# A change to a kernel

A Trainium2 kernel in Tile. Each change is traced through the code before it is run; then its result is given, and at the end why.

## The inputs

From the reference program:

~~~python
D_MODEL = 1024
BATCH = 1
SEQ = 256
DEPTH = 1
ATT_Q_HEADS = 8
ATT_KV_HEADS = 2
ATT_HEAD_DIM = 64
WINDOW = 128
ATT_BLOCK = 128
GLA_HEADS = 4
GLA_DK = 64
GLA_DV = 128
GLA_GATE_RANK = 16
GLA_GATE_NORMALIZER = 16.0
GLA_CHUNK = 64
N_EXPERTS = 32
TOP_K = 4
D_EXPERT = 1024
SWIGLU_LIMIT = 7.0
SWIGLU_ALPHA = 1.702
MOE_BLOCK = 128
NORM_EPS = 1e-6
ATT_WIDTH = ATT_Q_HEADS * ATT_HEAD_DIM
ATT_KV_WIDTH = ATT_KV_HEADS * ATT_HEAD_DIM
GLA_K_WIDTH = GLA_HEADS * GLA_DK
GLA_V_WIDTH = GLA_HEADS * GLA_DV
MIX_WIDTH = ATT_WIDTH + GLA_V_WIDTH
IN_SPLITS = (ATT_WIDTH, ATT_KV_WIDTH, ATT_KV_WIDTH, GLA_K_WIDTH, GLA_K_WIDTH, GLA_V_WIDTH, GLA_V_WIDTH, GLA_GATE_RANK)
IN_WIDTH = 2 * ATT_WIDTH + 2 * ATT_KV_WIDTH + 2 * GLA_K_WIDTH + 2 * GLA_V_WIDTH + GLA_GATE_RANK - ATT_WIDTH
HEAD_DIM = 64
NSA_HEADS = 4
NSA_W = NSA_HEADS * HEAD_DIM
NSA_CMP_LEN = 32
NSA_CMP_STRIDE = 16
NSA_CMP_HIDDEN = 256
NSA_SEL_BLOCK = 64
NSA_TOPN = 16
NSA_WINDOW = 512
MOBA_HEADS = 4
BIG = 1e9
def setup_inputs(seed=0):
    out = dict(first_inputs(seed))
    for name, value in second_inputs(seed + 1).items():
        if name != "x":
            out[name + "_2"] = value
    for name, value in third_inputs(seed + 2).items():
        if name != "x":
            out[name + "_3"] = value
    return out
def setup_inputs(seed=0):
    import zlib
    import numpy as np
    out = dict(_drawn_inputs(seed))
    spreads = {}
    factors = {'g_post_mix': 2.821,
     'g_post_ffn': 5.619,
     'sinks': 3.042,
     'b_mlp1': 4.62,
     'b_mlp2': 5.574,
     'c_3': 8.0,
     'w_ada_3': 8.0,
     'b_ada_3': 8.0,
     'norm1_3': 8.0,
     'norm2_3': 8.0,
     'w_in_3': 8.0,
     'w_ret_o_3': 8.0,
     'q_norm_3': 8.0,
     'kv_norm_3': 8.0,
     'w_uq_3': 8.0,
     'w_ukv_3': 8.0,
     'w_mla_o_3': 8.0,
     'w_out_3': 8.0,
     'w_grp_3': 8.0,
     'b_grp_3': 64.0,
     'w_exp_3': 8.0,
     'b_exp_3': 64.0,
     'w1_3': 8.0,
     'w3_3': 8.0,
     'w2_3': 8.0,
     'final_norm_3': 7.933}
    for name, (base, spread) in spreads.items():
        noise = np.random.default_rng([zlib.crc32(name.encode()), seed]).standard_normal(out[name].shape)
        drawn = base * np.exp(spread * noise) if base else spread * noise
        out[name] = __import__('jax').numpy.asarray(drawn.astype(out[name].dtype))
    for name, factor in factors.items():
        out[name] = (out[name] * factor).astype(out[name].dtype)
    return out
~~~

## The kernel

This version passes the check below. Parts that the changes do not touch are left out, as marked.

~~~python
import itertools
import math
from contextlib import ExitStack, contextmanager
import numpy as np
import concourse.bass as bass
import concourse.tile as tile
from concourse import mybir
F32 = mybir.dt.float32
F32R = mybir.dt.float32r
I32 = mybir.dt.int32
U32 = mybir.dt.uint32
AF = mybir.ActivationFunctionType
# ... lines 13 to 18 left out
P = 128
T = 256
D = 1024
KD = 8
# ... lines 23 to 25 left out
class Kern:
    def __init__(self, ctx, tc, a):
# ... lines 28 to 31 left out
        self.ring.add(ctx.enter_context(tc.tile_pool(name="ring", bufs=RING)), RING)
# ... lines 33 to 36 left out
        self.ada = ctx.enter_context(tc.tile_pool(name="ada", bufs=2))
# ... lines 38 to 48 left out
        self.iota_p = self.cload("iota_p", [P, 1], pool)
        self.iota_32 = self.cload("iota_32", [P, 1], pool)
        self.before = self.cload("before", [P, P], pool)
# ... lines 52 to 55 left out
    def banks(self, **tags):
# ... lines 57 to 77 left out
    def cload(self, name, shape, pool=None, eng=None):
# ... lines 79 to 87 left out
    def bank(self, use="x"):
        return self.ps[use].tile([P, 512], F32, tag="b", name="bank")
# ... lines 90 to 106 left out
    def wraw(self, src):
        if self.early:
            shape, w, _ = self.early.pop(0)
# ... lines 110 to 112 left out
    def wstream(self, src, nk, between=None, eng=None):
        if self.early:
            shape, w, done = self.early.pop(0)
# ... lines 116 to 134 left out
class Cycle:
    def __init__(self):
        self.pools, self.n, self.limit = [], 0, None
    def add(self, pool, bufs, turn=False):
# ... lines 139 to 147 left out
    def next(self):
        self.n += 1
        return self.pools[self.n % (self.limit or len(self.pools))]
# ... lines 151 to 162 left out
    K, N = w.shape
# ... lines 164 to 203 left out
    parts = [p if isinstance(p, tuple) else (1, p) for p in parts]
# ... lines 205 to 210 left out
class Ada:
    def __init__(self, K, c, w, b, pool=None):
        nc = K.nc
        pool = pool or K.const
        self.K, self.w = K, w
# ... lines 216 to 221 left out
    def tile(self, n, pe, wv=None):
        K, nc = self.K, self.K.nc
        wv = (K.wtile(K.a[self.w][n]) if wv is None else wv).rearrange("p (k n) -> p k n", k=KD)
        terms, ps = [], None
        if pe:
            ps = K.bank()[0:1, :256]
            for k in range(pe):
                nc.tensor.matmul(ps, self.c[:, k:k + 1], wv[:, k], start=k == 0, stop=k == pe - 1)
        if pe < KD:
            acc = self.pool.tile([P, 256], F32, tag="acc", name="acc")
            nc.vector.tensor_scalar(acc, wv[:, pe], self.c[:, pe:pe + 1], None, op0=ALU.mult)
            for k in range(pe + 1, KD):
                nc.vector.scalar_tensor_tensor(acc, wv[:, k], self.c[:, k:k + 1], acc, op0=ALU.mult, op1=ALU.add)
            terms.append((acc, K.ones[:, 0:1]))
        return n, terms, ps
# ... lines 237 to 239 left out
        K, nc = self.K, self.K.nc
# ... lines 241 to 246 left out
        ps = K.bank()
# ... lines 248 to 250 left out
        for _ in range(6):
# ... lines 252 to 254 left out
    def part(self, i):
        return self.mod[:, 8 * i:8 * i + 8]
    def tiles(self, ns, pe=lambda n: 0):
# ... lines 258 to 265 left out
    def steps(self, parts, pe=lambda n: 0):
        return self.tiles([4 * i + n for i in parts for n in range(4)], pe)
class Fill:
    def __init__(self, ad, ns):
        self.ad, self.ns, self.next, self.done = ad, ns, 0, 0
        self.w, self.ps, self.acc = [], [], []
# ... lines 272 to 274 left out
        K = self.ad.K
        for _ in range(min(m, KD * len(self.ns) - self.next)):
# ... lines 277 to 281 left out
    def copy(self):
        for i in range(len(self.acc), self.next // KD):
            acc = self.ad.pool.tile([P, 256], F32, tag="acc", name="acc")[0:1]
            self.ad.K.nc.scalar.copy(acc, self.ps[i])
            self.acc.append(acc)
# ... lines 287 to 292 left out
    ps = K.bank()[:, :T]
# ... lines 294 to 296 left out
def fold(K, sq, nk):
# ... lines 298 to 304 left out
    ps = rstd_sum(K, sq, nk)
# ... lines 306 to 309 left out
def mm_fm(K, out, w, j, x, first=True, last=True):
# ... lines 311 to 325 left out
def mm_tm(K, out, w, c, x, t, k0=0, first=True, last=True):
# ... lines 327 to 335 left out
        K.nc.tensor.matmul(out, lhsT(k), rhs(k), start=k == 0, stop=k == KD - 1)
def square_rows(K, pool, x, nk=KD):
    sq = pool.tile([P, nk, T], F32, tag="sq", name="sq")
    for k in range(0, nk, 2):
        K.nc.scalar.activation(out=sq[:, k:k + 2], in_=x[:, k:k + 2], func=AF.Square)
    return sq
def to_split(K, pool, x, shape, tag, step=2):
# ... lines 343 to 350 left out
class Sums:
    def __init__(self, K, pool, keep=None, tag="lat"):
        self.K = K
# ... lines 354 to 357 left out
        self.ps = [self.K.bank("u" if "u" in self.K.ps else "x")[:, 0:1] for _ in range(2)]
# ... lines 359 to 368 left out
    def rstd(self, eps=1e-6):
        K, nc = self.K, self.K.nc
        for t in range(2):
            nc.scalar.activation(out=self.r[:, t:t + 1], in_=self.ps[t], func=AF.Sqrt, scale=1.0 / D, bias=K.eps(eps))
        nc.vector.reciprocal(self.r, self.r)
    def rows(self):
        K = self.K
        ps = K.bank()[:, :T]
# ... lines 377 to 381 left out
    def __init__(self, K, pool, x, scale, shift, r, split=True, keep=False):
        self.K, self.pool, self.x, self.scale, self.shift, self.r, self.split = K, pool, x, scale, shift, r, split
# ... lines 384 to 401 left out
def norm_mod(K, pool, x, scale, shift, eps=1e-6, split=True):
    n = NormMod(K, pool, x, scale, shift, rstd_rows(K, pool, square_rows(K, pool, x), KD, D, eps), split)
# ... lines 404 to 407 left out
def transpose_to(K, out, x, n=P):
    K.nc.tensor.transpose(out, x, K.ident[:n, :n])
def mix1(K, ad, bm, also, then, man):
# ... lines 411 to 413 left out
    with ExitStack() as cs:
        pool = cs.enter_context(tc.tile_pool(name="m1", bufs=1))
        tmp = cs.enter_context(tc.tile_pool(name="m1t", bufs=2))
        with tc.manual_schedule(engines=MANUAL):
            next(mods)
# ... lines 419 to 421 left out
            fold(K, sq, KD)
            next(mods)
            ps = rstd_sum(K, sq, 2)
            next(mods)
            r = pool.tile([P, T], F32, name="rstd")
            nc.scalar.activation(out=r, in_=ps, func=AF.Sqrt, scale=1.0 / D, bias=K.eps(1e-6))
            nc.vector.reciprocal(r, r)
            next(mods)
            next(mods)
            A = K.const.tile([P, KD], F32, name="A1")
            nc.vector.scalar_tensor_tensor(A, ad.part(1), 1.0, g[:, 0:8], op0=ALU.add, op1=ALU.mult)
            norm = NormMod(K, pool, x, A, ad.part(0), r, keep=True)
            for k in range(KD):
                if k % 3 == 0:
                    next(mods)
# ... lines 437 to 452 left out
        b1 = K.const.tile([2 * E1, D], F32, name="b1")
# ... lines 454 to 456 left out
        rp = K.ada.tile([P, T], F32, tag="acc", name="route1_p")[:, :99]
        nc.gpsimd.dma_start(out=rp, in_=a["route1_p"])
# ... lines 459 to 467 left out
        def decays():
# ... lines 469 to 473 left out
            nc.scalar.copy(gaT, ps[:16, :T])
# ... lines 475 to 499 left out
        def attention():
# ... lines 501 to 510 left out
            nc.scalar.copy(akT, ps[:, :T])
# ... lines 512 to 514 left out
            nc.scalar.copy(av, ps[:, :T].rearrange("p (t n) -> p t n", t=2))
# ... lines 516 to 521 left out
            for t in (1, 0):
# ... lines 523 to 528 left out
                for jj in range(2):
                    ps = [K.bank().rearrange("p (j s) -> p j s", j=2) for _ in range(2)]
# ... lines 531 to 573 left out
            atts.append(to_split(K, pool, att, [P, 4, T], "att"))
        def linear():
# ... lines 576 to 588 left out
            for n in range(2):
# ... lines 590 to 593 left out
                nc.scalar.copy(v[:, :, 256 * n:256 * n + 256], ps)
# ... lines 595 to 601 left out
            ps = [K.bank()[:, :256].rearrange("p (q c i) -> p q c i", q=2, c=2) for _ in range(2)]
# ... lines 603 to 617 left out
            for c in range(3):
# ... lines 619 to 624 left out
                st = pool.tile([P, 2, P], F32, tag=("bsum", "up", "gaT")[c], name=f"state{c}")
                for q in range(2):
                    nc.vector.scalar_tensor_tensor(st[:, q], S[c][:, q], ex[2][:, q, 64 * c + 63:64 * c + 64], ps[:, q],
                                                   op0=ALU.mult, op1=ALU.add)
                S.append(st)
# ... lines 630 to 635 left out
            on = pool.tile([P, 2, 4, P], F32, name="on")
            junk = pool.tile([P, P], F32, name="junk")
            inter = [K.bank().rearrange("p (t q n) -> p t q n", t=2, q=2) for _ in range(2)]
# ... lines 639 to 645 left out
            for u in range(2):
                nc.scalar.copy(on[:, :, u::2], inter[u])
# ... lines 648 to 675 left out
            ogs.append(to_split(K, pool, og, [P, 4, T], "h"))
        att = attention()
        next(att)
        next(att)
        decays()
        weave(att, linear(), ad.steps((2, 4)), also)
        yb = [[K.bank() for _ in range(2)] for _ in range(2)]
        def output():
            for half, xs in enumerate((atts[0], ogs[0])):
# ... lines 685 to 693 left out
        nc.vector.scalar_tensor_tensor(A2, ad.part(4), 1.0, g[:, 16:24], op0=ALU.add, op1=ALU.mult)
        res = Residual(K, pool, yb)
        res.gain(ad.part(2), g[:, 8:16])
# ... lines 697 to 716 left out
        fill.copy()
    return x, A2, g, sums, wr, rp, b1, fill
class Residual:
    def __init__(self, K, pool, y, eps=1e-6):
        self.K, self.y, self.eps = K, y, eps
        self.ss = pool.tile([P, 2, 2], F32, tag="yss", name="yss")
    def square(self, t, n, junk):
        self.K.nc.scalar.activation(out=junk, in_=self.y[t][n], func=AF.Square, accum_out=self.ss[:, t, n:n + 1])
    def squares(self, pool, root=False):
        for t in range(2):
            for n in range(2):
                self.square(t, n, pool.tile([P, 2, 512], F32, tag="us", bufs=1, name="junk")[:, n])
                if root and n + t == 0:
                    self.K.nc.scalar.activation(out=pool.tile([P, 1], F32, name="root"), in_=self.ss[:, 0, 0:1], func=AF.Sqrt)
    def norm(self, pool):
        K, nc, ss = self.K, self.K.nc, self.ss
        rs = pool.tile([P, 2], F32, tag="yrs", name="yrs")
        yn = self.yn = pool.tile([P, 2, D], F32, tag="hf", name="yn")
        nc.vector.tensor_add(rs, ss[:, :, 0], ss[:, :, 1])
        nc.scalar.activation(out=rs, in_=rs, func=AF.Sqrt, scale=1.0 / D, bias=K.eps(self.eps))
# ... lines 737 to 747 left out
    def columns(self):
        self.ps = []
        for k in range(0, KD, 2):
            ps = self.K.bank().rearrange("p (k t) -> p k t", k=2)
            for j in range(2):
                for t in range(2):
                    transpose_to(self.K, ps[:, j, 128 * t:128 * t + 128], self.yn[:, t, 128 * (k + j):128 * (k + j) + 128])
            self.ps.append(ps)
    def add(self, x, k):
        for j in range(2):
# ... lines 758 to 768 stand in the diff
    f = lambda n: np.asarray(i[n])
    o["w_router"] = np.ascontiguousarray(f("w_router")[0].reshape(KD, P, E1).transpose(1, 0, 2)).reshape(P, KD * E1)
    key = E1 - 1 - np.arange(E1) + np.where(np.arange(E1) == 0, 1 << 16, 0)
# ... lines 772 to 778 stand in the diff
    o["w_mlp1"] = np.ascontiguousarray(w.transpose(0, 4, 1, 3, 2, 6, 5)).reshape(E1 * 8, P, 2048)
    b = f("b_mlp1")[0].reshape(E1, 2, 512, 2)
    o["b_mlp1"] = np.ascontiguousarray(b.transpose(1, 0, 3, 2)).reshape(2 * E1, D)
    w = f("w_mlp2")[0].reshape(E1, 4, 2, P, D)
    o["w_mlp2"] = np.ascontiguousarray(w.transpose(0, 1, 3, 2, 4)).reshape(E1 * 4, P, 2048)
    o["b_mlp2"] = np.ascontiguousarray(f("b_mlp2")[0])
    return o
def consts2():
    o = {}
    o["iota"] = np.tile(np.arange(P, dtype=np.float32), (P, 1))
    o["iota_p"] = np.arange(P, dtype=np.float32).reshape(P, 1)
    o["iota_32"] = (np.arange(P) % 32).astype(np.float32).reshape(P, 1)
    o["before"] = np.triu(np.ones((P, P), np.float32), 1)
    o["fold64"] = np.tile(np.eye(64, dtype=np.float32), (2, 1))
    o["iota64"] = (np.arange(P) % 64).astype(np.float32).reshape(P, 1)
    o["sel32"] = np.tile(np.eye(32, dtype=np.float32), (4, 1))
    return o
class Best:
    def __init__(self, K, pool, logits, n, k, room=None):
        nc = K.nc
        self.K, self.pool, self.n, self.k = K, pool, n, k
# ... lines 800 to 806 left out
        self.oh = pool.tile([P, 2, k, n], F32, name="toph") if room is None else room
# ... lines 808 to 831 left out
class Logits:
    def __init__(self, K, pool, w, b):
        self.K, self.pool, self.w, self.b, self.n = K, pool, w, b, w.shape[-1]
        self.ps = K.bank()[:self.n, :T]
# ... lines 836 to 839 left out
        self.K.nc.scalar.activation(out=self.lT, in_=self.ps, func=AF.Identity, bias=self.b)
    def rows(self):
        K, nc, n = self.K, self.K.nc, self.n
        lg = self.pool.tile([P, 2, n], F32, name="lg")
        ps = K.bank()[:, :2 * n].rearrange("p (t n) -> p t n", t=2)
# ... lines 845 to 854 left out
class Routes:
    def __init__(self, K, pool, mask, n, between=lambda: None):
        nc = K.nc
        self.K, self.n = K, n
        ps = K.bank()
# ... lines 860 to 869 left out
        self.count = pool.tile([1, n], F32, name="count")
        nc.vector.tensor_copy(self.count, ps[0:1, 64:64 + n])
    def rest(self, pool, gd, cap):
        K, nc, n = self.K, self.K.nc, self.n
        self.gd = gd
        ps = K.bank()
# ... lines 876 to 878 left out
        if cap:
            self.gp = pool.tile([P, 2, n, 2], F32R, name="gp")
            nc.scalar.copy(self.gp[:, :, :, 0], gd)
            nc.vector.tensor_tensor(self.gp[:, :, :, 1], gd, self.gp[:, :, :, 0].bitcast(F32), op=ALU.subtract)
            self.check(pool, float(cap))
        self.rankT = pool.tile([n, T], F32R, name="rankT")
        self.gateT = pool.tile([n, T], F32, name="gateT")
        nc.scalar.copy(self.rankT, ps[:n, :T])
        nc.scalar.copy(self.gateT, ps[:n, T:])
    def check(self, pool, cap):
        nc = self.K.nc
        top = pool.tile([1, 1], F32, name="topc")
        if not isinstance(cap, float):
            nc.vector.tensor_tensor(self.count, self.count, cap, op=ALU.subtract)
            cap = 0.0
        nc.vector.reduce_max(top, self.count, axis=AX.X)
        nc.vector.tensor_scalar(top, top, cap, None, op0=ALU.is_gt)
        self.over = pool.tile([1, 1], I32, name="over")
        nc.vector.tensor_copy(self.over, top)
def halves(K, pool):
    K.fold = K.cload("fold64", [P, 64], pool)
    K.iota64 = K.cload("iota64", [P, 1], pool)
class Tokens:
    def __init__(self, K, pool, hT):
        self.K, self.hT, self.ps = K, hT, {}
        self.h = pool.tile([P, 2, D], F32R, name="tokh")
        self.l = pool.tile([P, 2, D], F32R, name="tokl")
    def rows(self, q):
        n, t = q // 2, q % 2
        ps = self.ps[q] = self.K.bank()
        for k in range(4):
            transpose_to(self.K, ps[:, 128 * k:128 * k + 128], self.hT[:, 4 * n + k, 128 * t:128 * t + 128])
    def h_of(self, q):
        t, c = q % 2, slice(512 * (q // 2), 512 * (q // 2) + 512)
        self.K.nc.scalar.copy(self.h[:, t, c], self.ps[q])
# ... lines 914 to 925 left out
class Order:
    def __init__(self, K, pool, key):
        n = E1
# ... lines 929 to 935 left out
        self.cap = pool.tile([P, n], F32, name="caprow")
        self.b1 = pool.tile([P, 16, n], F32, name="b1cols")
        self.key = key
    def keep(self, mask):
        for t in range(2):
            self.nc.gpsimd.tensor_copy(self.mask[:, t], mask[:, t:t + 1].broadcast_to([P, 4, E1]))
    def make(self, K, tmp, R, b1):
        nc, n = K.nc, E1
        mask = self.mask.rearrange("p t q n -> p t (q n)")
        ps = K.bank()
# ... lines 946 to 950 left out
        nc.vector.scalar_tensor_tensor(k, ps[:, :n + 1], float(E1), self.key, op0=ALU.mult, op1=ALU.add)
        gt = tmp.tile([P, n], F32, bufs=1, name="ogt")
        nc.vector.tensor_scalar(gt, k[:, :n], k[:, n:n + 1], None, op0=ALU.is_gt)
        pos = tmp.tile([P, 1], F32, bufs=1, name="opos")
        nc.vector.reduce_sum(pos, gt, axis=AX.X)
        nc.vector.tensor_scalar(self.perm, K.iota[:, :n], pos, None, op0=ALU.is_equal)
# ... lines 957 to 959 left out
        ps = K.bank()
        nc.tensor.matmul(ps[0:1, :n], K.iota_p[:n], perm, start=True, stop=True)
        nc.vector.tensor_copy(self.ids, ps[0:1, :n])
        ps = K.bank()
        rankT = R.rankT.bitcast(F32)
        for t in range(2):
            s = slice(128 * t, 128 * t + 128)
            nc.tensor.matmul(ps[:, n * t:n * t + n], rankT[:, s], perm, start=True, stop=True)
            nc.tensor.matmul(ps[:, 64 + n * t:64 + n * t + n], R.gateT[:, s], perm, start=True, stop=True)
        nc.tensor.matmul(ps[:n, 256:512], perm, rankT, start=True, stop=True)
        nc.vector.tensor_copy(self.both.rearrange("p a t n -> p (a t n)"), ps[:, :4 * n])
# ... lines 971 to 978 stand in the diff
        nc.vector.tensor_copy(self.cap, ps[:, :n])
        R.check(self.pool, self.cap[0:1])
    def expert(self, place):
        return self.nc.values_load(self.ids[0:1, place:place + 1], engines=(mybir.EngineType.SP,), min_val=0, max_val=E1 - 1)
def bias_columns(K, b1, sel, out):
    n = sel.shape[-1]
    for half in range(2):
        r = slice(E1 * half, E1 * half + E1)
        ps = K.bank()[:, :8 * n].rearrange("p (j n) -> p j n", j=8)
        for j in range(8):
            K.nc.tensor.matmul(ps[:, j], b1[r, 128 * j:128 * j + 128], sel[r], start=True, stop=True)
        K.nc.scalar.copy(out[:, 8 * half:8 * half + 8], ps)
class Pick:
    def __init__(self, K, R, places):
        self.rank = [[R.rank[:, t, p:p + 1] for p in places] for t in range(2)]
        self.R, self.places = R, places
        self.sel = [K.sel[:E1, p:p + 1] for p in places]
        self.base = 0
# ... lines 997 to 1000 left out
class PickAt(Pick):
    def __init__(self, K, pool, R, ctr, base, cap=None):
# ... lines 1003 to 1012 left out
        if cap is not None:
            nc.vector.tensor_tensor(t2[:, 0], cap, oh, op=ALU.mult)
            nc.vector.reduce_sum(off, t2[:, 0], axis=AX.X)
        nc.vector.tensor_scalar_add(off, off, float(base))
# ... lines 1017 to 1022 left out
        nc.vector.tensor_scalar(sel, K.iota_32, ctr, None, op0=ALU.is_equal)
# ... lines 1024 to 1026 left out
        self.R, self.base = R, off
    def gate(self, e):
        return self.gates
def gather(K, pool, pk, tok, caps, out):
    nc = K.nc
    C = sum(caps)
    at = [sum(caps[:e]) for e in range(len(caps))]
    oh = pool.tile([P, 2, GATHER], F32R, tag="oh", bufs=1, name="oh")
    for t in range(2):
        for e, cap in enumerate(caps):
# ... lines 1037 to 1039 left out
    st = pool.tile([P, 4, T], F32R, tag="st", name="st")
    out += [(xg[:, :, o:o + cap], gs[:, e:e + 1], st[:, e]) for e, (o, cap) in enumerate(zip(at, caps))]
    yield
    was = None
    for k in range(KD):
        ps = K.bank()[:, :C]
# ... lines 1046 to 1049 left out
        if was:
            nc.scalar.copy(*was)
        was = xg[:, k, :C], ps
        yield
    nc.scalar.copy(*was)
    ps = K.bank()
    for e, (o, cap) in enumerate(zip(at, caps)):
# ... lines 1057 to 1060 left out
    yield
    nc.vector.tensor_copy(gs[:, :len(caps)], ps[:, :len(caps)])
    for e0 in range(0, len(caps), 2):
        some = list(enumerate(caps))[e0:e0 + 2]
        pb = K.bank().rearrange("p (e t) -> p e t", t=T)
        for e, _ in some:
# ... lines 1067 to 1098 stand in the diff
        ids = {0: 0}
        def tile_of(name, per, e, n):
            p = places[e]
            if p and p not in ids:
                ids[p] = order.expert(p)
            return row(a[name], ids[p] * per + n) if p else a[name][n]
        chains = []
        def advance():
            for c in list(chains):
                if next(c, c) is c:
# ... lines 1109 to 1116 left out
        K.ring.add(cs.enter_context(tc.tile_pool(name="morering", bufs=EXTRA)), EXTRA)
        with tc.tile_pool(name="m2p", bufs=1) as pool:
            order = Order(K, rt, rp[:, 1:34])
            b2 = K.cload("b_mlp2", [E1, D], rt)
            norm = NormMod(K, pool, x, A2, sh2, sums.rows(), split=False)
            fill.go(2)
            lg = Logits(K, pool, wr, rp[:E1, 0:1])
# ... lines 1124 to 1131 left out
            fill.copy()
# ... lines 1133 to 1140 left out
            best = Best(K, rt, lg, E1, 4, wr.rearrange("p (t k) n -> p t k n", t=2))
            tok.h_of(0)
            tok.h_of(1)
            R = Routes(K, rt, best.mask, E1, lambda: tok.l_of(0))
# ... lines 1145 to 1149 left out
        with ExitStack() as c2:
            pool = c2.enter_context(tc.tile_pool(name="m2", bufs=2))
            got = [[] for _ in GROUPS]
            def pick(g, R):
                places = GROUPS[g]
                return gather(K, pool, Pick(K, R, places), tok, [CAPS[p] for p in places], got[g])
            side = [pick(0, R)]
            def step(n=1):
                for _ in range(n):
                    while side and next(side[0], side) is side:
# ... lines 1160 to 1167 left out
            fill.copy()
            fill.columns()
            banks.close()
            c2.enter_context(K.banks(u=2, y=2, t=2, x=2))
# ... lines 1172 to 1181 left out
            for e in range(E1 + 1):
# ... lines 1183 to 1185 left out
                if e < E1:
                    g = group[e]
                    xe, gs, st = got[g][GROUPS[g].index(places[e])]
                    new = ex[e] = Expert1(K, pool, xe, gs, order.b1[:, :, places[e]], CAPS[places[e]], advance,
                                          lambda n, e=e: take("w_mlp1", 8, e, n), lambda n, e=e: take("w_mlp2", 4, e, n))
                    new.st = st
                    if e and last[e] and e + 1 < E1:
                        side.append(pick(g + 1, order))
                    if e == 1:
                        side.append(start())
                    for q in range(4):
                        new.up(0, (q,))
                        if e == q == 0:
                            R.rest(rt, best.dense(rt, best.softmax()), None)
                            made = order.make(K, rt, R, b1)
                            next(made)
# ... lines 1202 to 1205 left out
                    chains.append(new.act(0))
                else:
                    flush()
                    rest = [old.w2(2), old.w2(3)]
# ... lines 1210 to 1212 left out
                if old:
                    for q in (2, 3):
                        old.down(q, rest[q - 2] if e == E1 else None)
                    if e == E1:
                        for i in range(2):
                            K.presplit(i, KD)
                    chains.append(old.rows())
                if e < E1:
# ... lines 1221 to 1224 left out
                if old:
                    if e < E1 and last[e - 1]:
# ... lines 1227 to 1229 left out
                    side.append(scatter(K, out, old.st, *old.y))
                step()
                if e < E1:
# ... lines 1233 to 1237 left out
                    chains.append(new.act(1))
# ... lines 1239 to 1248 left out
        banks.enter_context(K.banks(x=8))
        overflow1(K, R, order.cap, b1, tok, out, res)
        with tc.tile_pool(name="m2e", bufs=1) as pool:
            res.norm(pool)
            res.columns()
    return res
class Expert1:
# ... lines 1256 to 1280 stand in the diff
        self.acting.add(half)
# ... lines 1282 to 1300 stand in the diff
            self.acting.discard(half)
        return steps()
    def down(self, q, w=None):
        K = self.K
        w = self.w2(q) if w is None else w
# ... lines 1306 to 1319 stand in the diff
                                               op1=ALU.subtract)
            yield
            self.rowed = False
        return steps()
def swiglu(K, pool, u, b, a, cap):
    nc = K.nc
    g, s, l = (pool.tile([P, 4 * WIDE], F32, tag=n, bufs=1, name=n)[:, :4 * cap].rearrange("p (c s) -> p c s", c=4)
               for n in ("sg", "ss", "sl"))
    for o, ps, v in ((g, u[0], b[0]), (l, u[1], b[1])):
# ... lines 1329 to 1336 left out
    nc.vector.scalar_tensor_tensor(a, l, 1.0, g, op0=ALU.add, op1=ALU.mult)
def overflow1(K, R, cap, b1, tok, out, res):
    nc, tc, a = K.nc, K.tc, K.a
    rv = nc.values_load(R.over[0:1, 0:1], min_val=0, max_val=1)
    with tc.If(rv > 0):
        with tc.tile_pool(name="ov1", bufs=1) as pool, ExitStack() as cs, K.own(cs, 1, 0):
# ... lines 1343 to 1349 stand in the diff
                    x, gs, st = got[0]
                    b = pool.tile([P, 16, 1], F32, tag="ovb", name="ovb")
                    bias_columns(K, b1, pk.expert.bitcast(F32), b)
                    chain = []
                    def advance():
                        if chain:
                            weave(chain.pop())
                    ex = Expert1(K, pool, x, gs, b[:, :, 0], WIDE, advance,
# ... lines 1358 to 1365 left out
                    weave(scatter(K, out, st, *ex.y))
# ... lines 1367 to 1371 left out
def rel_bucket_table():
    n = np.maximum(255 - np.arange(384), 0)
    nf = np.maximum(n, 1).astype(np.float32)
    large = 16 + (np.log(nf / np.float32(16)) / np.float32(math.log(8.0)) * np.float32(16)).astype(np.int32)
    return np.where(n < 16, n, np.minimum(large, 31))
def host3(i):
# ... lines 1378 to 1401 left out
    o["w_out2"] = np.ascontiguousarray(f("w_out")[0].reshape(4, 2, P, D).transpose(0, 2, 1, 3)).reshape(4, P, 2048)
    o["ln2"] = np.concatenate([cols(f(n)[0]) for n in ("ln1_g", "ln1_b", "ln2_g", "ln2_b")], 1)
    o["w_ff1"] = lay(f("w_ff1")[0], 256)
    o["w_ff2"] = np.ascontiguousarray(f("w_ff2")[0].reshape(16, 2, P, D).transpose(0, 2, 1, 3)).reshape(16, P, 2048)
    o["rel"] = np.ascontiguousarray(f("rel_bias").T)
    return o
def consts3():
# ... lines 1409 to 1411 left out
    o["buckets"] = ((np.arange(32)[:, None] == b[None, :]) & (dist >= 0)).astype(np.float32)
    o["future"] = np.tile(np.where(dist >= 0, 0.0, NEG).astype(np.float32), (8, 1))
    o["flip"] = np.ascontiguousarray(np.eye(P, dtype=np.float32)[::-1])
    L = [128, 64, 32, 16, 8, 4, 2, 1]
    t = np.arange(T)
    o["seg"] = np.concatenate([np.tile((t % n != 0).astype(np.float32), (P, 1)) for n in L[1:]], 1)
# ... lines 1418 to 1421 left out
def bias_maps(K, tmp, keep):
# ... lines 1423 to 1430 left out
    ps = K.bank()
# ... lines 1432 to 1436 left out
    def load(h):
# ... lines 1438 to 1441 left out
        rows.append(r)
    load(0)
    load(2)
    for _ in range(3):
        yield
    for h in range(0, 8, 2):
        ps = K.bank()
# ... lines 1449 to 1455 left out
class Attend:
    def __init__(self, K, pool, tmp):
        self.K, self.pool, self.tmp = K, pool, tmp
    def probs(self, q, k, bias, out, gate=None):
        K, nc, tmp = self.K, self.K.nc, self.tmp
        nh = 2 * len(q)
        sv = {}
        for t in (1, 0):
# ... lines 1464 to 1467 left out
            ps = [K.bank().rearrange("p (c s) -> p c s", c=2) for _ in range(2)]
# ... lines 1469 to 1482 left out
            if gate is not None:
# ... lines 1484 to 1491 left out
        for n in range(nh):
# ... lines 1493 to 1498 left out
            out.append(pn)
# ... lines 1500 to 1502 left out
def mixers2(K, x, res, bias, mixed, pool, tmp, output):
# ... lines 1504 to 1511 left out
    for k in range(0, KD, 2):
        c = slice(k, k + 2)
        res.add(x, k)
        nc.scalar.copy(xs.h[:, c], x[:, c])
        nc.vector.tensor_tensor(xs.l[:, c], x[:, c], xs.h[:, c].bitcast(F32), op=ALU.subtract)
    pair = [P, 2, T]
    def put(k0, src, n=2):
        s = slice(k0, k0 + n)
        nc.scalar.copy(mixed.h[:, s], src)
        nc.vector.tensor_tensor(mixed.l[:, s], src, mixed.h[:, s].bitcast(F32), op=ALU.subtract)
    def proj(n):
        parts = K.wstream(a["w_in2"][n], KD)
        ps = K.bank().rearrange("p (c t) -> p c t", c=2)
# ... lines 1525 to 1528 left out
        parts = K.wstream(a["w_in2"][n], KD)
        ps = K.bank().rearrange("p (t n) -> p t n", t=2)
# ... lines 1531 to 1533 left out
    def kept(ps, name, scale=1.0):
# ... lines 1535 to 1554 left out
    at = Attend(K, pool, tmp)
    wbias = lambda h0: (lambda n, S: bias[:, h0 + n, 256 - S:])
    def values(po, n, terms):
        o = po[64 * (n % 2):64 * (n % 2) + 64, n // 2]
        for i, (v, p) in enumerate(terms):
# ... lines 1560 to 1565 left out
    def hgrn():
# ... lines 1567 to 1585 left out
        for l, n in enumerate((128, 64, 32, 16, 8, 4, 2, 1, 0)):
# ... lines 1587 to 1612 left out
            for t in range(1 if n == 128 else 2):
                ts = slice(128, 256) if n == 128 else slice(128 * t, 128 * t + 128)
                ss = slice(0, 128) if n == 128 else ts
                ps = [K.bank()[:, :256].rearrange("p (c t) -> p c t", c=2) for _ in range(2)]
# ... lines 1617 to 1648 left out
        ps = K.bank().rearrange("p (c t) -> p c t", c=2)
# ... lines 1650 to 1658 left out
    def compress():
        kvps = proj(2)
        blks = []
        for v in range(2):
# ... lines 1663 to 1665 left out
            nc.scalar.copy(kv[:, :T], kvps[:, v])
# ... lines 1667 to 1676 left out
            nc.scalar.copy(two[:, :, 0], blk)
            nc.vector.tensor_tensor(two[:, :, 1], blk, two[:, :, 0].bitcast(F32), op=ALU.subtract)
            blks.append(two.rearrange("p l h n -> p l (h n)"))
        yield
        hid = [pool.tile([P, 2, 15], F32, name=f"hid{v}") for v in range(2)]
        for v in range(2):
# ... lines 1683 to 1691 left out
            nc.scalar.copy(h, ps)
# ... lines 1693 to 1701 left out
        ps = K.bank()
# ... lines 1703 to 1705 left out
        ps = K.bank()
# ... lines 1707 to 1709 left out
    def nsa():
# ... lines 1711 to 1720 left out
        for t, S in ((0, 7), (1, 15)):
# ... lines 1722 to 1724 left out
            ps = [K.bank() for _ in range(2)]
# ... lines 1726 to 1788 left out
        ps = K.bank().rearrange("p (c t) -> p c t", c=2)
# ... lines 1790 to 1805 left out
        ps = K.bank().rearrange("p (c t) -> p c t", c=2)
# ... lines 1807 to 1814 left out
    for _ in gated():
        next(cv)
    weave(nsa(), compress(), hgrn(), cv, moba())
def mix2(K, x, res, bias, ad, man):
    nc, tc, a = K.nc, K.tc, K.a
    ada = ad.steps((1, 0, 4, 3))
    with ExitStack() as cs:
# ... lines 1822 to 1835 left out
        with tc.tile_pool(name="n1", bufs=1) as pool, tc.tile_pool(name="n1t", bufs=2) as tmp:
# ... lines 1837 to 1839 left out
        tmp = cs.enter_context(tc.tile_pool(name="n2t", bufs=2))
# ... lines 1841 to 1913 left out
        late.append(ad.tile(9, KD))
# ... lines 1915 to 1933 left out
class LayerNorm:
    def __init__(self, K, pool, x, xn, yb, g, b):
        self.K, self.x, self.xn, self.yb, self.g, self.b = K, x, xn, yb, g, b
        self.st = pool.tile([P, 2, 2, 6], F32, name="lnst")
# ... lines 1938 to 1940 left out
        K, nc, xn, mv = self.K, self.K.nc, self.xn, self.mv
# ... lines 1942 to 1956 left out
        nc, x, g, b, ps = self.K.nc, self.x, self.g, self.b, self.ps[k // 2]
# ... lines 1958 to 2013 left out
def mix3(K, x, sums, ad, late, g, early, man):
# ... lines 2015 to 2018 left out
    rest = ad.tiles((10, 11))
    with ExitStack() as cs:
        pool = cs.enter_context(tc.tile_pool(name="p3", bufs=1))
        tmp = cs.enter_context(tc.tile_pool(name="p3t", bufs=2))
# ... lines 2023 to 2050 left out
        ps = proj(1)
# ... lines 2052 to 2091 left out
        parts = K.wstream(a["w_ukv"][0], 2)
# ... lines 2093 to 2098 left out
        parts = K.wstream(a["w_ukv"][1], 2)
# ... lines 2100 to 2105 left out
        def attention():
            for c in range(0, KD, 4):
# ... lines 2108 to 2136 left out
                for q in range(2):
                    po = K.bank().rearrange("p (c t) -> p c t", c=2)
                    pn = []
                    for n in (2 * q, 2 * q + 1):
# ... lines 2141 to 2144 left out
                        pn.append(tmp.tile([P, 384], F32, tag="pn", name="pn"))
# ... lines 2146 to 2177 left out
        def head(hd):
# ... lines 2179 to 2190 left out
            st = tmp.tile([P, 384], F32, tag="pn", name="st")
# ... lines 2192 to 2211 left out
            if not yr:
                yr.append(Split(pool.tile([P, KD, T], F32R, tag="qn", name="yrh"), pool.tile([P, KD, T], F32R, name="yrl")))
# ... lines 2214 to 2252 left out
        was = None
# ... lines 2254 to 2258 left out
        for n in range(4):
# ... lines 2260 to 2265 left out
            was = n, ps
# ... lines 2267 to 2273 left out
def moe3(K, x, r, A2, sh2, g2, wr, br, fin, ad, ex, banks, man):
    nc, tc, a = K.nc, K.tc, K.a
    with ExitStack() as cs:
# ... lines 2277 to 2307 left out
        with ExitStack() as c3:
# ... lines 2309 to 2339 left out
            for e in range(33):
# ... lines 2341 to 2373 left out
                if prev:
# ... lines 2375 to 2379 left out
                    if n % 2:
                        _, gs, st = got[n // 4]
# ... lines 2382 to 2401 left out
        with K.banks(x=8):
# ... lines 2403 to 2412 left out
        self.K, self.pool = K, pool
# ... lines 2414 to 2428 left out
        nc, pool, K = self.K.nc, self.pool, self.K
# ... lines 2430 to 2445 left out
def gather3(K, pool, R, tok, e0, out):
    nc = K.nc
    ne, cap = 4, CAP3
# ... lines 2449 to 2457 left out
    st = pool.tile([P, 2, T], F32R, tag="st", name="st")
# ... lines 2459 to 2461 left out
        ps = K.bank().rearrange("p (h e s) -> p h e s", h=2, e=ne)
# ... lines 2463 to 2469 left out
    ps = K.bank()
# ... lines 2471 to 2481 left out
    nc.vector.tensor_scalar(st, pb, K.iota64, None, op0=ALU.is_equal)
class Expert3:
    def __init__(self, K, pool, xg, y, w13, w2):
        self.K, self.pool, self.xg, self.y, self.w13, self.w2 = K, pool, xg, y, w13, w2
# ... lines 2486 to 2489 left out
        K, nc = self.K, self.K.nc
# ... lines 2491 to 2500 left out
    def keep(self):
        self.us = self.pool.tile([P, 512], F32, tag="us", name="us")
        self.K.nc.scalar.copy(self.us, self.u)
    def fold(self):
        K, nc = self.K, self.K.nc
        self.ps = K.bank()[:, :256].rearrange("p (c s) -> p c s", c=4)
# ... lines 2507 to 2509 left out
        nc, ps = self.K.nc, self.ps
# ... lines 2511 to 2514 left out
        K, nc = self.K, self.K.nc
# ... lines 2516 to 2519 left out
def scatter3(K, pool, add, gs, st, y, n):
    nc = K.nc
    yl = pool.tile([P, D], F32R, tag="yl", bufs=1, name="yl")[:n]
    yh = pool.tile([P, D], F32R, tag="yh", bufs=1, name="yh")[:n]
# ... lines 2524 to 2528 left out
    was = None
    for k in range(0, KD, 2):
        ps = K.bank().rearrange("p (k t) -> p k t", k=2)
# ... lines 2532 to 2537 left out
        was = k, ps
        yield
    add(*was)
def overflow3(K, R, tok, x, g2, sums):
    nc, tc, a = K.nc, K.tc, K.a
    rv = nc.values_load(R.over[0:1, 0:1], min_val=0, max_val=1)
    with tc.If(rv > 0):
        with tc.tile_pool(name="ov3", bufs=1) as pool:
# ... lines 2546 to 2551 left out
            with tc.For_i(0, 32) as e:
                for base in range(CAP3, T, CAP3):
# ... lines 2554 to 2556 left out
                    x3, gs, st = got[0]
# ... lines 2558 to 2578 left out
def program(tc, a):
    with ExitStack() as ctx:
        K = Kern(ctx, tc, a)
        nc = K.nc
        with K.scope("c3"):
            c3 = K.const
            kept = K.dram.tile([P, 8, T], F32, name="kept")
            with K.scope("c1"), tc.tile_pool(name="ada1", bufs=3) as pool:
# ... lines 2587 to 2589 left out
                banks, man = ExitStack(), ExitStack()
# ... lines 2591 to 2612 left out
    for part in (host1(inputs), host2(inputs), host3(inputs), host4(inputs),
                 consts1(), consts2(), consts3(), consts4()):
# ... lines 2615 to 2623 left out
~~~

## The check

Each version is built for the chip and then run in the instruction-level simulator with its race detector on. The run must end, and the outputs must be finite and agree with the reference within bounds. A version can fail by a data race, a semaphore race, a deadlock, NaN or inf, wrong values, a read of memory that it has not written, or a refusal by the build. The simulator fills memory that was never written with NaN and refuses most reads of bytes that still belong to an earlier tile. Tile gives a tile its slot at its first write; tiles of one tag take their slots in the order in which the code first writes them, while other ready work may be reordered; a deadlock over slots is found when the kernel is built.

## Change 1, to the kernel above

~~~diff
--- before.py
+++ after.py
@@ -758,11 +758,18 @@
             self.K.nc.vector.scalar_tensor_tensor(x[:, k + j], self.ps[k // 2][:, j], self.s[:, k + j:k + j + 1], x[:, k + j],
                                                   op0=ALU.mult, op1=ALU.add)
 E1 = 32
-WIDE, NARROW, WIDES = 128, 64, 5
-CAPS = [WIDE] * WIDES + [NARROW] * (E1 - WIDES)
-GROUPS = ([(0,)] + [(n, WIDES + 2 * n - 2, WIDES + 2 * n - 1) for n in range(1, WIDES)]
-          + [tuple(range(n, min(n + 4, E1))) for n in range(3 * WIDES - 2, E1, 4)])
+WIDE, NARROW, SLIM = 128, 64, 32
+WIDES, NARROWS = 5, 11
+CAPS = [WIDE] * WIDES + [NARROW] * NARROWS + [SLIM] * (E1 - WIDES - NARROWS)
 GATHER = 2 * WIDE
+def grouped():
+    w, n, s = (iter([p for p in range(1, E1) if CAPS[p] == c]) for c in (WIDE, NARROW, SLIM))
+    out = [(0,)]
+    for kinds in [(s, n, w, s), (s, n, s, s)] * 4:
+        out.append(tuple(p for k in kinds for p in [next(k, None)] if p is not None))
+    rest = [*w, *n, *s]
+    return out + [tuple(rest[i:i + 4]) for i in range(0, len(rest), 4)]
+GROUPS = grouped()
 EXTRA = 4
 def host2(i):
     o = {}
@@ -772,7 +779,7 @@
     p = np.zeros((P, 99), np.float32)
     p[:E1, 0] = f("b_router").reshape(E1)
     p[:, 1:33], p[:, 33] = key, np.tile(key, 4)
-    p[:, 34:98] = np.tile(np.eye(64, dtype=np.float32), (2, 1))
+    p[:, 34:98] = np.kron(np.eye(2), np.tile(np.eye(32), (2, 1)))
     p[:, 98] = np.arange(P) % 64
     o["route1_p"] = p
     w = f("w_mlp1")[0].reshape(E1, 4, 2, P, 2, 512, 2)
@@ -971,8 +978,10 @@
         nc.scalar.copy(self.rankT, ps[:n, 256:512])
         yield
         cap = tmp.tile([P, 1], F32, bufs=1, name="ocap")
-        nc.vector.tensor_scalar(cap, pos, float(CAPS.count(WIDE)), float(WIDE - NARROW), op0=ALU.is_lt, op1=ALU.mult)
-        nc.vector.tensor_scalar_add(cap, cap, float(NARROW))
+        more = tmp.tile([P, 1], F32, bufs=1, name="omore")
+        nc.vector.tensor_scalar(cap, pos, float(WIDES), float(WIDE - NARROW), op0=ALU.is_lt, op1=ALU.mult)
+        nc.vector.tensor_scalar(more, pos, float(WIDES + NARROWS), float(NARROW - SLIM), op0=ALU.is_lt, op1=ALU.mult)
+        nc.vector.scalar_tensor_tensor(cap, more, float(SLIM), cap, op0=ALU.add, op1=ALU.add)
         nc.vector.tensor_scalar(gt[:n], K.ident[:n, :n], cap[:n], None, op0=ALU.mult)
         ps = K.bank()
         nc.tensor.matmul(ps[:, :n], K.ones[:n], gt[:n], start=True, stop=True)
@@ -1067,32 +1076,35 @@
             nc.tensor.matmul(pb[:, e - e0], pk.sel[e].broadcast_to([pk.sel[e].shape[0], P]), pk.slots(), start=True, stop=True)
         yield
         for e, cap in some:
-            slot = K.iota64 if cap == NARROW else K.iota_p
+            slot = {WIDE: K.iota_p, NARROW: K.iota64, SLIM: K.iota_32}[cap]
             if pk.base == 0:
                 nc.vector.tensor_scalar(st[:, e], pb[:, e - e0], slot, None, op0=ALU.is_equal)
             else:
                 nc.vector.tensor_scalar(st[:, e], pb[:, e - e0], pk.base, slot, op0=ALU.subtract, op1=ALU.is_equal)
 def scatter(K, out, st, yh, yl):
     nc = K.nc
-    was = None
+    was = []
+    halves = yh.shape[-1] < D
     for t in range(2):
+        s = st[:, 128 * t:128 * t + 128]
+        ps = [K.bank() for _ in range(2)]
+        for i, y in enumerate((yh, yl)):
+            for n in range(2):
+                if halves:
+                    r = slice(64 * n, 64 * n + 64)
+                    nc.tensor.matmul(ps[n], s[r], y[r], start=i == 0, stop=i == 1)
+                else:
+                    nc.tensor.matmul(ps[n], s, y[:, 512 * n:512 * n + 512], start=i == 0, stop=i == 1)
         for n in range(2):
-            ps = K.bank()
             c = slice(512 * n, 512 * n + 512)
-            s = st[:, 128 * t:128 * t + 128]
-            nc.tensor.matmul(ps, s, yh[:, c], start=True, stop=False)
-            nc.tensor.matmul(ps, s, yl[:, c], start=False, stop=True)
-            if was:
-                nc.vector.tensor_add(*was)
-            was = out[:, t, c], out[:, t, c], ps
-            yield
-    nc.vector.tensor_add(*was)
+            nc.vector.tensor_add(out[:, t, c], out[:, t, c], ps[n])
+        yield
 def moe1(K, x, sums, wr, rp, b1, fill, A2, sh2, gt2, gpost, banks, man, then):
     nc, tc, a = K.nc, K.tc, K.a
     with ExitStack() as cs:
         rt = cs.enter_context(tc.tile_pool(name="route", bufs=1))
         out = rt.tile([P, 2, D], F32, name="moe")
-        K.fold, K.iota64 = rp[:, 34:98], rp[:, 98:99]
+        K.fold32, K.iota64 = rp[:, 34:98], rp[:, 98:99]
         places = [p for g in GROUPS for p in g]
         group = [g for g, ps in enumerate(GROUPS) for _ in ps]
         last = [e == E1 - 1 or group[e + 1] > group[e] for e in range(E1)]
@@ -1256,25 +1268,28 @@
     def __init__(self, K, pool, x, gs, b1, cap, advance, w1, w2):
         self.K, self.pool, self.x, self.gs, self.b1, self.cap = K, pool, x, gs, b1, cap
         self.advance, self.w1, self.w2 = advance, w1, w2
-        self.parts = P // cap
+        self.banks = 2 if cap == WIDE else 1
+        self.parts = 2 if cap == SLIM else 1
         self.a = pool.tile([P, KD * WIDE], F32, tag="a", name="a")[:, :KD * cap].rearrange("p (k s) -> p k s", k=KD)
         self.acting, self.rowed = set(), False
+    def product(self, out, x, w, n, k):
+        m, cap = self.parts, self.cap
+        r = 0 if self.banks == 2 else 64 * n + cap * (k % m)
+        self.K.nc.tensor.matmul(out[n % self.banks][r:r + cap], x[:, k], w[:, k % 2, 512 * n:512 * n + 512],
+                                start=k < m, stop=k >= KD - m)
     def products(self, out, x, q, w):
-        m, cap = self.parts, self.cap
         w = w.rearrange("p (k n) -> p k n", k=2)
-        for n in range(2):
-            for j in range(2):
-                k = 2 * q + j
-                r = slice(cap * (k % m), cap * (k % m) + cap)
-                self.K.nc.tensor.matmul(out[n][r], x[:, k], w[:, j, 512 * n:512 * n + 512], start=k < m, stop=k >= KD - m)
-            if n == 0:
+        for j in range(2):
+            for n in range(2):
+                self.product(out, x, w, n, 2 * q + j)
+            if j == 0:
                 self.advance()
     def up(self, half, tiles=(0, 1, 2, 3)):
         K = self.K
         for q in tiles:
             w = self.w1(4 * half + q)
             if q == 0:
-                self.u = [K.bank("u" if "u" in K.ps else "x") for _ in range(2)]
+                self.u = [K.bank("u" if "u" in K.ps else "x") for _ in range(self.banks)]
             self.products(self.u, self.x, q, w)
     def act(self, half):
         K, nc, cap = self.K, self.K.nc, self.cap
@@ -1282,19 +1297,22 @@
         u = self.u
         def steps():
             us = self.pool.tile([P, 2, 512], F32, tag="us", bufs=1, name="us")
-            nc.scalar.copy(us[:, 0], u[0])
-            nc.vector.tensor_copy(us[:, 1], u[1])
+            for n in range(self.banks):
+                (nc.scalar.copy, nc.vector.tensor_copy)[n](us[:, n], u[n])
             yield
-            tr = []
-            for n in range(2):
-                ps = K.bank("t" if "t" in K.ps else "x")[:, :4 * cap].rearrange("p (c s) -> p c s", c=4)
+            ps = [K.bank("t" if "t" in K.ps else "x") for _ in range(self.banks)]
+            for n in range(self.banks):
                 for c in range(4):
                     part = us[:, n, 128 * c:128 * c + 128]
                     if self.parts > 1:
-                        nc.tensor.matmul(ps[:, c], part, K.fold, start=True, stop=True)
+                        nc.tensor.matmul(ps[n][:, 64 * c:64 * c + 64], part, K.fold32, start=True, stop=True)
                     else:
-                        transpose_to(K, ps[:, c], part)
-                tr.append(ps)
+                        transpose_to(K, ps[n][:, 128 * c:128 * c + 128], part)
+            if self.banks == 2:
+                tr = [p.rearrange("p (c s) -> p c s", c=4) for p in ps]
+            else:
+                tr = ps[0][:, :8 * cap].rearrange("p (c n s) -> p c n s", c=4, n=2)
+                tr = [tr[:, :, n] for n in range(2)]
             yield
             b = [self.b1[:, 8 * half + 4 * n:8 * half + 4 * n + 4] for n in range(2)]
             yield from swiglu(K, self.pool, tr, b, self.a[:, 4 * half:4 * half + 4], cap)
@@ -1306,14 +1324,14 @@
         while q // 2 in self.acting:
             self.advance()
         if q == 0:
-            self.yp = [K.bank("y" if "y" in K.ps else "x") for _ in range(2)]
+            self.yp = [K.bank("y" if "y" in K.ps else "x") for _ in range(self.banks)]
         self.products(self.yp, self.a, q, w)
     def rows(self):
         nc = self.K.nc
         self.rowed = True
         def steps():
-            yh, yl = self.y = [self.pool.tile([P, D], F32R, tag=n, bufs=1, name=n) for n in ("yh", "yl")]
-            for n in range(2):
+            yh, yl = self.y = [self.pool.tile([P, D], F32R, tag=n, bufs=1, name=n)[:, :512 * self.banks] for n in ("yh", "yl")]
+            for n in range(self.banks):
                 c = slice(512 * n, 512 * n + 512)
                 nc.scalar.activation(out=yh[:, c], in_=self.yp[n], func=AF.Copy, scale=self.gs)
                 nc.vector.scalar_tensor_tensor(yl[:, c], self.yp[n], self.gs, yh[:, c].bitcast(F32), op0=ALU.mult,
@@ -1343,7 +1361,7 @@
             ctr = pool.tile([P, 1], F32, name="ctr")
             nc.vector.memset(ctr, 0.0)
             with tc.For_i(0, E1) as e:
-                for base in range(0, T - NARROW, WIDE):
+                for base in range(0, T - SLIM, WIDE):
                     pk = PickAt(K, pool, R, ctr, base, cap)
                     got = []
                     weave(gather(K, pool, pk, tok, (WIDE,), got))
~~~

### Trace

1. Hunks, in order:
- Constants: `SLIM` 32; `CAPS` becomes 5×128, 11×64, 16×32; `GROUPS` comes from `grouped()`.
- `host2`: `route1_p` columns 34:98 become a 128×64 kron.
- `Order.make`: new [P,1] tile `omore`; the `cap` arithmetic.
- `gather`: slot column chosen by cap, adding `K.iota_32`.
- `scatter`: two "x" banks per `t`, and 64-row operands when `yh` is 512 wide.
- `moe1`: `K.fold` becomes `K.fold32`.
- `Expert1`: `banks`, `parts` and `product`; bank counts for u, t and y; widths of `yh` and `yl`.
- `overflow1`: range end `T - SLIM`.

2. `grouped()` by hand. w = 1..4, n = 5..15, s = 16..31.
- g1 = (16,5,1,17), 256 slots. g2 = (18,6,19,20), 160.
- g3 = (21,7,2,22). g4 = (23,8,24,25).
- g5 = (26,9,3,27). g6 = (28,10,29,30).
- g7: s gives 31, n gives 11, w gives 4, s is empty, so (31,11,4), 224.
- g8: s is empty and n gives 12, so (12,) alone.
- rest = 13,14,15, which is g9.

The total is 1+6·4+3+1+3 = 32 places, each once. No group exceeds `GATHER` = 256 or the 4 rows of `st`. The new fact is that g8 has one member in the middle of the run. Formerly only (0,) was single; the others had 3 or 4.

3. Is `fold32` right? Row 64a+32b+i has its one at column 32a+i. With `part` stationary, output column 32n+s sums the two parities of half n, and those rows are 64n+32(k%2)+s, as `product` writes them. The view `[:, :8*cap]` is 256 columns as (c 4, n 2, s 32), stride 64 per c, matching `64 * c`. For NARROW it is 512 columns with stride 128, matching the transpose. Both agree.

4. Can groups in one bank clear each other's bits? SLIM writes rows 0, 32, 64 and 96, 32 rows each, with `start=k < m`, m = 2: k=0 and k=1 each start their own quadrant, for each n. NARROW starts rows 0-63 and 64-127 once each. The Trainium skill's PSUM page gives the zero region as bank × quadrants written, so the four groups are independent. The start partitions are the legal 0/32/64/96.

5. Caps: pos<5 gives 64+32+32 = 128; pos<16 gives 32+32 = 64; otherwise 32. `more` is written just before it is read. `range(0, 224, 128)` gives bases 0 and 128, the same as range(0,192,128).

6. `scatter` values: SLIM rows have `st` one-hot on p%32, so 64 rows sum both parities; NARROW uses p%64. `yh` and `yl` keep 512 columns written by one bank. Row tiles 0 and 64 write different banks, `ps[0]` and `ps[1]`, so two row tiles never share a bank inside one `t`. Gates for the 32-row replicas come from lines 1057 to 1060, which are left out; no finding is drawn there.

7. Does `product`'s new order (j outer) starve u? `out[1]` is now first written before the first `advance()`. It may wait for the copies in the previous `act`, but those copies run on ScalarE and VectorE and read finished sums, so they need nothing later on TensorE.

8. Does the single-member g8 upset the rotation of `st`? `st = pool.tile([P, 4, T], F32R, tag="st", name="st")` is in pool "m2", `bufs=2`. So g7 and g8 hold the two slots, and g9's `st` takes g7's after g7's last reader, the scatter of g7's last expert.

9. The places before g8 number 1+24+3 = 28, so place 12 is e = 28 and place 4 is e = 27. At e = 28, `last[28]` is true since `group[29]` is 9. So `if e and last[e] and e + 1 < E1: side.append(pick(g + 1, order))` queues g9's gather at the top of that trip. Only later in the same trip does `side.append(scatter(K, out, old.st, *old.y))` queue the scatter of e = 27, which reads g7's `st`.

10. `side` is served from the front: `while side and next(side[0], side) is side`. So the whole gather of g9 is emitted before the first instruction of that scatter. In a group of two or more, the scatter of the previous group's last expert enters on the group's first trip, and the next pick enters on its last trip, so the order is the reverse. For e = 3, the middle of g1, nothing is picked; at e = 4 `pick(2)` follows the scatter of e = 0, queued at e = 1. Only g8 inverts this.

11. Can the scatter slip past? Gather g9 has three experts: e0 = 0 takes one `pb = K.bank()` and e0 = 2 another. Those are two tiles of "x", and `K.banks(u=2, y=2, t=2, x=2)` gives "x" two slots. Each pb is freed only when VectorE's `nc.vector.tensor_scalar(st[:, e], pb[:, e - e0], ...)` has read it. Those writes are the first of g9's `st`, so they wait for g7's `st` to be released. The release needs the scatter's matmuls. The scatter's `ps = [K.bank() for _ in range(2)]` are the next "x" tiles, and one tag's tiles are first written in code order, so they wait for the pb banks. The circle is st(g9) → scatter(e=27) → "x" banks → pb → st(g9). Reordering other ready work does not break it.

12. Could the lines left out break it? Of lines 1227 to 1229, just before the append, at least the first runs only when `e < E1 and last[e - 1]`. Draining `side` there would still emit the gather first. They are unseen, and some doubt stays.

13. Weighing: the arithmetic, PSUM groups, fold and capacities hold. The one fault is the slot cycle at e = 28, certain on every schedule by the printed lines, and met when the kernel is built. The forecast is a deadlock over the slots of `st` and the "x" banks.

Verdict before the run: it deadlocks (chance of passing: 17 in 100).

### Result

The version deadlocked.

~~~text
DeadlockException: Deadlock detected!
Tile st_6711 (needed by I-6843, InstTensorScalarPtr from kernel.py::1081) is waiting for a slot of tag 'st' (without tag= or offset=, a tile's tag is its name) of pool 'm2' (bufs=2); all of that tag's slots are held by st_5991, st_6490.
Tile bank_6848 (needed by I-6850, InstMatmult from kernel.py::1097) is waiting for a slot of tag 'b' of pool 'psx' (bufs=2); all of that tag's slots are held by bank_6840, bank_6845.
Tile w_6996 (needed by I-6997, InstDMACopy from kernel.py::105) is waiting for a slot of tag 'w' (without tag= or offset=, a tile's tag is its name) of pool 'morering' (bufs=4); all of that tag's slots are held by w_6856, w_6870, w_6878, w_6982.
If the tiles on a line above must be live at the same time, raise bufs= for their tag or give some of them another tag.
  line 2637, in kernel: with tile.TileContext(nc) as tc:
~~~

## Trying a fix

Steps 8 to 11 found it: `st_6711` is g9's, `st_5991` and `st_6490` those of g7 and g8, `bank_6840` and `bank_6845` the two pb tiles, `bank_6848` the scatter's. `w_6996` likely waits behind them. No one-place group may follow g0, so `grouped()` must change.

~~~diff
--- before.py
+++ after.py
@@ -766,5 +766,5 @@
     w, n, s = (iter([p for p in range(1, E1) if CAPS[p] == c]) for c in (WIDE, NARROW, SLIM))
     out = [(0,)]
-    for kinds in [(s, n, w, s), (s, n, s, s)] * 4:
+    for kinds in ([(s, n, w, s), (s, n, s, s)] * 4)[:7]:
         out.append(tuple(p for k in kinds for p in [next(k, None)] if p is not None))
     rest = [*w, *n, *s]
~~~

Seven rounds end at g7 = (31,11,4), and the rest becomes g8 = (12,13,14,15): 256 slots, exactly `GATHER`, and four rows of `st`. Its gather is queued at e = 27, after the scatter of e = 24 entered at e = 25. All 32 places still occur once. The remaining risk is a value fault hidden by the deadlock, chiefly the 32-row gates in left-out lines 1057 to 1060; the smaller bank counts look sound. Chance of passing: 80 in 100.

The patched version passed the check.

The run confirms the regrouping; the patched version was not run on a chip. It cures the fault for these counts and gives up nothing of the change, but `[:7]` is hard-coded. "No one-place group may follow g0, so `grouped()` must change" is too strong: a last group of one queues no pick (`e + 1 < E1`), and the queue order could change instead. The remark on `w_6996` guessed at left-out lines.

## Why change 1 failed

The deciding rule: a slot is freed only after its tile's last use, and by the check's text tiles of one tag are first written in code order. Before the change every group after (0,) had three or four places, so each group queued the earlier scatter on its first trip and the next gather, where one was left, on its last. That kept the last reader ahead of the writer that needed its slot.

On a chip. The build stops while the instructions are being ordered, so no program exists and nothing reaches a chip.

The trace in hindsight. Steps 9 to 11 decided it, and they hold: 1+24+3 = 28 places stand before g8, and range(0, 3, 2) gives two `pb`.

Step 12's doubt over left-out lines is settled: the build found the cycle. Line 1097 is the WIDE branch of `scatter`, which fits place 4 at e = 27.

Step 6 left the gates of the 32-row replicas open because those lines are not printed. The pass of the patched version clears them under the check.

To carry over. When a change regroups work whose group tiles share the slots of one tag, list the group sizes to the end, including when iterators run dry. Check that no group queues a later group's writer ahead of the last reader of the slot it needs, where that reader in turn waits for a slot that cannot be freed before the writer has run.
